# A change to a kernel

A Trainium2 kernel in raw Bass. Each change is traced through the code before it is run; then its result is given, and at the end why.

## The inputs

From the reference program:

~~~python
D_MODEL = 1024
BATCH = 1
SEQ = 256
DEPTH = 2
D_FF = 2816
N_EVEN = (DEPTH + 1) // 2
N_ODD = DEPTH // 2
N_ADA = 9
EPS = 1e-6
NEG_INF = -1e30
Q_BLOCK = 128
CONV_WIDTH = 512
CONV_GROUPS = 8
CONV_TAPS = 3
MLA_HEADS = 8
MLA_NOPE = 64
MLA_ROPE = 32
MLA_V = 64
Q_LORA = 256
KV_LORA = 128
ROPE_THETA = 10000.0
HY_IN = 3 * CONV_WIDTH + Q_LORA + KV_LORA + MLA_ROPE
HY_MIX = CONV_WIDTH + MLA_HEADS * MLA_V
NSA_HEADS = 16
NSA_KV_HEADS = 2
NSA_GROUP = NSA_HEADS // NSA_KV_HEADS
NSA_DK = 64
CMP_BLOCK = 32
CMP_STRIDE = 16
CMP_HID = 128
SLC_BLOCK = 64
N_SEL = 8
WINDOW = 512
FORCE_SCORE = 1e4
NSA_KV_W = 2 * NSA_KV_HEADS * NSA_DK
NSA_IN = NSA_HEADS * NSA_DK + 3 * NSA_KV_W + 3 * NSA_HEADS
N_MIXERS = 2
CONV_WIDTH_2 = 31
N_HEADS = 8
HEAD_DIM = 64
QK_WIDTH = N_HEADS * 2 * HEAD_DIM
V_WIDTH = N_HEADS * 2 * HEAD_DIM
RMS_EPS = 1e-6
SUBLN_EPS = 1e-5
LN_EPS = 1e-5
N_CONV_LAYERS = (DEPTH + 1) // 2
N_ATTN_LAYERS = DEPTH // 2
_drawn_inputs = setup_inputs
def setup_inputs(seed=0):
    out = dict(first_inputs(seed))
    for name, value in second_inputs(seed + 1).items():
        if name != "x":
            out[name + "_2"] = value
    return out
def setup_inputs(seed=0):
    import zlib
    import numpy as np
    out = dict(_drawn_inputs(seed))
    spreads = {}
    factors = {'norm_g': 3.615,
     'hy_q_norm': 8.0,
     'hy_kv_norm': 8.0,
     'nsa_cmp_pe': 21.264,
     'nsa_gate_b': 23.262,
     'attn_lambda_q1_2': 6.694,
     'attn_lambda_q2_2': 3.944,
     'conv_b_pw1_2': 2.667,
     'conv_ln_b_2': 2.809}
    for name, (base, spread) in spreads.items():
        noise = np.random.default_rng([zlib.crc32(name.encode()), seed]).standard_normal(out[name].shape)
        drawn = base * np.exp(spread * noise) if base else spread * noise
        out[name] = __import__('jax').numpy.asarray(drawn.astype(out[name].dtype))
    for name, factor in factors.items():
        out[name] = (out[name] * factor).astype(out[name].dtype)
    return out
~~~

## The kernel

This version passes the check below. Parts that the changes do not touch are left out, as marked.

~~~python
import math
from contextlib import ExitStack
from itertools import groupby
import numpy as np
import concourse.bass as bass
from concourse import mybir
F32 = mybir.dt.float32
F32R = mybir.dt.float32r
BF16 = mybir.dt.bfloat16
I32 = mybir.dt.int32
ALU = mybir.AluOpType
ACT = mybir.ActivationFunctionType
AXX = mybir.AxisListType.X
P = 128
T = 256
TT = T // P
D = 1024
KD = D // P
FF = 2816
STEP = 2 * P
NSTEP = FF // STEP
SLAB = 2048
EPS = 1e-6
DVE_TAPS = 20
NADA = 9
PAIR = 4
# ... lines 27 to 31 left out
def inv_freq():
    half = 16
    return (np.float32(10000.0) ** (-np.arange(half, dtype=np.float32) / np.float32(half))).astype(np.float32)
VEC = {}
def _columns():
    at = 0
# ... lines 38 to 66 left out
    def take(self, name, n=1):
        v = self.get(name, 0)
        self[name] = v + n
        return v
def program(nc, x_in, pos_in, vec_in, con_in, ada_in, stream_in, out):
    ctx = ExitStack()
    with ctx:
        def sb(name, shape, dt=F32):
            return ctx.enter_context(nc.sbuf_tensor(name, shape, dt))
        def ps(name, shape):
            return ctx.enter_context(nc.psum_tensor(name, shape, F32))
        def sem(name):
            return ctx.enter_context(nc.semaphore(name))
# ... lines 80 to 85 left out
        hf = sb("hf", [P, KD, T])
# ... lines 87 to 95 left out
        root = sb("root", [P, TT])
        var = sb("var", [P, 8])
        vec = sb("vec", [P, NVEC])
        cact = sb("cact", [P, 8])
        mod = sb("mod", [P, 2 * NADA * KD])
# ... lines 101 to 106 stand in the diff
        ident_b = sb("ident_b", [P, P], BF16)
        causal_b = sb("causal_b", [P, P], BF16)
        dist_b = sb("dist_b", [P, TT, T], BF16)
        cmp_b = sb("cmp_b", [P, TT, NCMP], BF16)
# ... lines 111 to 116 left out
        vt = sb("vt", [P, TT, D])
        ot = sb("ot", [P, TT, D])
# ... lines 119 to 121 left out
        sums = sb("sums", [P, 3, 8])
        rec = sb("rec", [P, 8])
        gates = sb("gates", [P, TT, 48])
        Y = ps("Y", [P, KD, T])
        AB = ps("AB", [P, 2, 512])
        M = ps("M", [P, 512])
# ... lines 128 to 143 left out
        sq_ready = sem("sq_ready")
        pair_ready = sem("pair_ready")
        y_ready = sem("y_ready")
        stat_ready = sem("stat_ready")
        root_ready = sem("root_ready")
        rstd_ready = sem("rstd_ready")
# ... lines 150 to 157 left out
        dve_link = sem("dve_link")
# ... lines 159 to 173 left out
        p_ready = sem("p_ready")
        t_ready = sem("t_ready")
# ... lines 176 to 182 stand in the diff
        ot_ready = sem("ot_ready")
        turned = sem("turned")
# ... lines 185 to 201 left out
        def v(name, i=0, n=1, rows=slice(None)):
            at = VEC[name][0] + i
            return vec[rows, at:at + n]
        def modv(layer, j, k=0, n=1):
            at = (layer * NADA + j) * KD + k
# ... lines 207 to 213 left out
        for n in range(6):
            layer, j = divmod(n, 3)
            plan.append(("norm", n))
# ... lines 217 to 219 left out
        for n in range(6):
            layer, j = divmod(n, 3)
            plan.append(("norm", 6 + n))
# ... lines 223 to 225 left out
        NSLAB = sum({"ffn": 3 * NSTEP, "hybrid": 14, "nsa": 16, "conformer": 12, "diff": 16}.get(kind, 0)
                    for kind, *_ in plan)
        SQ_DONE, n_sq = {}, 0
        for kind, *a in plan:
            if kind in ("norm", "final", "conformer") or kind == "add" and a[0] >= 6:
                n_sq += KD
            elif kind == "hybrid":
                n_sq += 3
            if kind == "norm":
                SQ_DONE[a[0]] = n_sq
        ADA_FFN = {0: (4, 10), 1: (16, 10), 2: (26, 8), 3: (34, 2)}
        ADA_MIX = (14, 15)
        LEAD = {"mla": 1, "nsa": 2, "diff": 2}
        def score_bank(g, lead):
            b = g % (lead + 1)
            return Y[:, 2 * b:2 * b + 2, :].rearrange("p k t -> p (k t)") if b < 2 else AB[:, 0, :]
        def turn_bank(G):
            return Y[:, 4 + 2 * (G % 2):6 + 2 * (G % 2), :].rearrange("p k t -> p (k t)")
        def out_bank(bt):
            return M if bt % 2 == 0 else N
# ... lines 246 to 249 left out
        blocks = [hf[:, 2 * kv:2 * kv + 2, :].rearrange("p k t -> p (k t)")[:, 0:32 * NCMP] for kv in range(2)]
# ... lines 251 to 255 left out
        def mla_groups():
            gs = []
            for t in range(TT):
# ... lines 259 to 267 left out
        def nsa_groups():
            gs, bt = [], 0
            for t in range(TT):
                for g in range(2):
                    for branch in range(3):
# ... lines 273 to 283 left out
                        else:
                            nk = (t + 1) * P
                            for h in range(0, 8, 2):
# ... lines 287 to 292 left out
                                at = (branch - 1) * P + g * 64
# ... lines 294 to 318 left out
        def result_bank(eng, c, n, b):
            last = c["slab"] - c["ahead"] - 1
            if n % 3 == 1:
                j = last - 3 + b
                eng.wait_ge(used[j % 3], j // 3 + 1)
            elif b < 3:
                eng.wait_ge(y_ready, 3 * (n // 3 * 2 + n % 3 // 2) + b + 1)
            else:
                eng.wait_ge(used[last % 3], last // 3 + 1)
        @block.sync
        def _(sp):
# ... lines 330 to 343 left out
            def begin():
# ... lines 345 to 348 left out
                sp.dma_start(hf[:, :, :].rearrange("p k t -> p (k t)")[:, 0:NCON], con_in).then_inc(con_loaded, 16)
# ... lines 350 to 398 left out
        def _(pe):
# ... lines 400 to 410 left out
            def begin():
                pe.wait_ge(const_ready, 1)
                cols(0)
                stat_tree(hf)
                for q in range(1, 4):
                    cols(q)
            def sums(parts, ones_):
                for i, (done, n, sq) in enumerate(parts):
                    pe.wait_ge(done, n)
                    for t in range(TT):
                        mm = nc.tensor.matmul(M[:, t:t + 1], sq[:, t * P:(t + 1) * P], ones_[:, 0:1],
                                              start=(i == 0 and t == 0), stop=(i == len(parts) - 1),
                                              skip_group_check=True)
                mm.then_inc(stat_ready, 1)
            def spread():
                pe.wait_ge(root_ready, TT * c.take("stat") + TT)
                for t in range(TT):
                    mm = nc.tensor.matmul(N[:, t * P:(t + 1) * P], root[:, t:t + 1].to_broadcast([P, P]),
                                          ident[:, :], start=True, stop=True)
                mm.then_inc(rstd_ready, 1)
            def stat(n_chunks, ones_, base=0):
                s0 = c.take("sq", n_chunks)
# ... lines 433 to 441 stand in the diff
                    c.take("sq", KD)
                elif n >= 6:
                    stat(KD, ones[1024])
                elif n:
                    stat_tree(hf)
# ... lines 447 to 449 left out
            def up(ab, slot, between=None):
                for cc in range(2):
                    if cc and between:
                        between()
                    for k in range(KD):
                        at = k * 2 * P + cc * P
                        mm = mm3(AB[:, ab, cc * T:(cc + 1) * T], hi[slot][:, at:at + P], lo[slot][:, at:at + P],
                                 h_hi[:, k, :], h_lo[:, k, :], k == 0, k == KD - 1)
                mm.then_inc(used[slot], 1)
            def by_chunk(banks):
                js = [c.take("slab") for _ in banks]
                for k in range(KD):
                    wait_h(k)
                    for j, bank in zip(js, banks):
# ... lines 464 to 466 left out
                        for cc in range(2):
                            at = k * 2 * P + cc * P
# ... lines 469 to 473 left out
            def down(slot, t_hi=g_hi, t_lo=g_lo, first=False, last=False):
                for n in range(KD):
                    for cc in range(2):
                        at = cc * D + n * P
# ... lines 478 to 483 left out
            def ffn(f):
                q0, n_ada = ADA_FFN.get(f, (0, 0))
                g0 = c.take("g", NSTEP)
# ... lines 487 to 495 left out
                pe.wait_ge(glo_done, g0 + 1)
                down(ring[2][0], first=True)
                def steps(lo_i, hi_i, ada):
                    with pe.Fori(lo_i, hi_i) as i:
# ... lines 500 to 502 left out
                        pe.wait_ge(gf_done, i + g0)
# ... lines 504 to 507 left out
                        pe.wait_ge(glo_done, i + g0)
# ... lines 509 to 516 left out
                pe.wait_ge(glo_done, g0 + NSTEP)
# ... lines 518 to 538 left out
            def features(outs, paced=False):
                w_hi, w_lo, done = slab()
                for cc in range(2):
                    for k in range(KD):
                        if paced and cc == 0:
                            wait_h(k)
                        at = k * 2 * P + cc * P
# ... lines 546 to 560 left out
            def turn(n_chunks):
                for m in range(n_chunks // 2):
                    bank = result((h_ready, c["h"] + KD - n_chunks + 2 * m + 2))
                    for cc in range(2):
                        for t in range(TT):
                            at = (2 * m + cc) * P
# ... lines 567 to 569 left out
            def attention(groups, lead, beside=None):
                g0 = c.take("grp", len(groups))
# ... lines 572 to 583 left out
                def transposes(g):
# ... lines 585 to 589 left out
                    for u in range(len(gr["units"])):
                        for t in range(gr["tiles"]):
                            at = u * gr["room"] + t * P
# ... lines 593 to 620 left out
            def hybrid():
# ... lines 622 to 633 left out
                for h in range(0, 8, 2):
                    outs = halves(result("a", "d"))
                    for cc in range(2):
                        for r in range(2):
                            at = r * D + (h + cc) * P
# ... lines 639 to 642 left out
                for h in range(0, 8, 2):
                    outs = halves(result("a"))
                    for cc in range(2):
                        at = (h + cc) * P
# ... lines 647 to 649 left out
                for t in range(TT):
                    bank = result("d")
                    vh, vl = (s_[:, 0:8 * P].rearrange("p (h n) -> p h n", h=8)[:, :, 64:128] for s_ in (w_hi, w_lo))
# ... lines 653 to 718 left out
            def diff():
# ... lines 720 to 726 left out
                nc.tensor.matmul(bank[:, 0:2], ones[128][:, :], small[:, 4:6], start=True, stop=True
# ... lines 728 to 731 left out
                pe.wait_ge(ot_ready, TT)
                turn(8)
                out_product()
            steps = {"begin": begin, "norm": norm, "ffn": ffn, "add": add, "final": final, "hybrid": hybrid, "nsa": nsa,
                     "conformer": conformer, "diff": diff}
            for kind, *a in plan:
                if kind in steps:
                    steps[kind](*a)
        @block.gpsimd
# ... lines 741 to 755 stand in the diff
                        pool.wait_ge(dw_part, k - 1)
                    n = TAPS - taps_dve[k]
# ... lines 758 to 761 left out
            for kind, *a in plan:
                if kind == "conformer":
                    diagonals()
                if kind == "norm" and a[0] >= 6:
                    c.take("sq", KD)
                elif kind in ("norm", "final", "conformer"):
                    tree(hf)
                elif kind == "add" and a[0] >= 6:
                    tree(ysq)
                elif kind == "hybrid":
                    c.take("sq", 3)
        @block.scalar
        def _(act):
            c = Count()
            def link(ins):
                act_n = c.take("link") + 1
                ins.then_inc(act_link, 1)
                act.wait_ge(act_link, act_n)
            def split(slot, n):
                if not isinstance(n, int) or n:
                    act.wait_ge(used[slot], n)
                act.wait_ge(raw_in[slot], n * 16 + 16)
                nc.scalar.activation(hi[slot][:, :], raw[slot][:, :], ACT.Copy).then_inc(hi_done[slot], 1)
            def next_slab():
                if c.get("ahead", 0):
                    c["ahead"] -= 1
                else:
                    j = c.take("slab")
                    split(j % 3, j // 3)
# ... lines 791 to 795 left out
            def begin():
                act.wait_ge(vec_loaded, 16)
                nc.scalar.activation(cact[:, :], v("c", 0, 8), ACT.Silu).then_inc(act_ready, 1)
# ... lines 799 to 805 stand in the diff
                        act.wait_ge(x_new, c["x_new"] - KD + k + 1)
                    nc.scalar.activation(hf[:, k, :], x[:, k, :], ACT.Square).then_inc(sq_ready, 1)
            def rope_tables():
                act.wait_ge(rope_in, 1)
                nc.scalar.activation(sin_, qT[:, 1, :], ACT.Sin, scale=small[:, 3:4])
                nc.scalar.activation(cos_, qT[:, 3, :], ACT.Sin).then_inc(rope_ready, 1)
            def norm(n):
                c.take("hh", KD)
                if n in DEFERRED:
                    g = pre_gain(n)
                    for k in range(KD):
                        act.wait_ge(x_new, c["x_new"] - KD + k + 1)
                        nc.scalar.activation(h_hi[:, k, :], x[:, k, :], ACT.Copy, scale=g[:, k:k + 1]
                                             ).then_inc(hh_ready, 1)
                        nc.scalar.activation(hf[:, k, :], x[:, k, :], ACT.Square).then_inc(sq_ready, 1)
                    return
# ... lines 822 to 827 stand in the diff
                        nc.scalar.activation(h_hi[:, k, :], hf[:, k, :], ACT.Identity,
                                             bias=modv(n // 3, 3 * (n % 3), k)).then_inc(hh_ready, 1)
                    else:
                        nc.scalar.activation(h_hi[:, k, :], hf[:, k, :], ACT.Copy).then_inc(hh_ready, 1)
            def g_split(g, to=g_hi):
                act.wait_ge(gf_done, g + 1)
                nc.scalar.activation(to[:, :], gf[:, :], ACT.Copy).then_inc(ghi_done, 1)
            def ffn(f):
                g0 = c.take("g", NSTEP)
# ... lines 837 to 842 left out
                (sa, na), (sb_, nb), (sw, nw) = step_slots(j0)
# ... lines 844 to 850 left out
                def step(i, a_bank, slot_b, n_b, first=False, a=True):
                    if first:
                        split(sb_, i + nb)
                    silu_of(i + (g0 - 1), a_bank, slot_b, n_b)
                    if not first:
                        split(sb_, i + nb)
                    split(sw, i + nw)
                    g_split(i + (g0 - 1))
                    if a:
                        split(sa, i + (na + 1))
# ... lines 861 to 863 left out
                step(NSTEP - 1, AB[:, A, :], sb_, NSTEP - 1 + nb, a=False)
                j = c["slab"] - 2
# ... lines 866 to 871 stand in the diff
                if n >= 6:
                    for b in range(KD // 2):
                        result_bank(act, c, n, b)
# ... lines 875 to 893 stand in the diff
            def ready(j):
                j += c["base"]
# ... lines 896 to 907 left out
            def attention(groups, lead, beside=None):
                g0 = c.take("grp", len(groups))
                b0 = c.take("batch", groups[-1]["batch"] + 1)
                for s_, gr in enumerate(groups):
                    G, bt = g0 + s_, b0 + gr["batch"]
# ... lines 913 to 917 left out
                    for u in range(len(gr["units"])):
                        at = u * gr["room"]
                        ins = nc.scalar.activation(
                            pr[:, G % 3, at:at + gr["nk"]], score_bank(s_, lead)[:, at:at + gr["nk"]], ACT.Exp,
                            bias=nmax[:, G % 4, u:u + 1], accum_out=sums[:, bt % 3, gr["sums"] + u:gr["sums"] + u + 1])
# ... lines 923 to 925 left out
            def turn(n_chunks, gain_=None, first=0):
                for m in range(n_chunks // 2):
                    bk = bank()
                    act.wait_ge(turned, c.take("turned") + 1)
                    for cc in range(2):
                        k = first + 2 * m + cc
                        scale = 1.0 if gain_ is None else gain_
                        nc.scalar.activation(h_hi[:, k, :], halves(bk)[cc], ACT.Copy, scale=scale
                                             ).then_inc(hh_ready, 1)
            def hybrid():
# ... lines 936 to 939 left out
                for n, (to, k1) in enumerate(((0, 2), (2, 1))):
# ... lines 941 to 944 left out
                    for k in range(k1):
                        nc.scalar.activation(hf[:, to + k, :], vt[:, n, k * T:(k + 1) * T], ACT.Square
                                             ).then_inc(sq_ready, 1)
# ... lines 948 to 955 left out
                nc.scalar.activation(z_hi[:, 0:T], hf[:, 3, :], ACT.Copy).then_inc(lat_hi, 1)
                def copy_u(n, j):
# ... lines 958 to 960 left out
                    nc.scalar.activation(silu[:, (n % 2) * T:(n % 2 + 1) * T], bank()[:, 0:T], ACT.Copy
# ... lines 962 to 965 left out
                for h in range(0, 8, 2):
                    passing() if h < 6 else ready(5)
                    read(nc.scalar.activation(qT[0:64, h:h + 2, :].rearrange("p h t -> p (h t)"), bank()[0:64, :],
                                         ACT.Copy))
                next_slab()
                for h in range(0, 8, 2):
                    passing()
                    read(nc.scalar.activation(kT[0:64, h:h + 2, :].rearrange("p h t -> p (h t)"), bank()[0:64, :],
                                         ACT.Copy))
# ... lines 975 to 980 left out
                act.wait_ge(yc_done, 2)
                ready(9)
# ... lines 983 to 988 stand in the diff
                start_mixer()
                for _ in range(3):
                    next_slab()
                for j in range(4):
                    ready(j)
                    read(nc.scalar.activation(qT[:, 2 * j:2 * j + 2, :].rearrange("p k t -> p (k t)"), bank(), ACT.Copy,
                                         scale=0.125))
                    next_slab()
                for kv in range(2):
# ... lines 998 to 1001 left out
                    nc.scalar.activation(t3[0:64, :, :], b3[0:64, :, :], ACT.Copy)
                    nc.scalar.activation(t3[64:128, :, 0:T - 1], b3[64:128, :, 1:T], ACT.Copy
# ... lines 1004 to 1006 left out
                for n in range(2):
# ... lines 1008 to 1012 left out
                    read(nc.scalar.activation(k3[64:128, :, 1, :], b3[64:128, :, :], ACT.Copy))
# ... lines 1014 to 1017 left out
                for kv in range(2):
                    act.wait_ge(blk_ready, kv + 1)
                    nc.scalar.activation((g_hi, z_hi)[kv][:, 0:32 * NCMP], blocks[kv], ACT.Copy).then_inc(cmp_hi, 1)
# ... lines 1021 to 1027 left out
                nc.scalar.activation(kcz[0:64, 0, :], bk[0:64, 0:2 * NCMP], ACT.Copy)
                read(nc.scalar.activation(kcz[64:128, 1, :], bk[64:128, 0:2 * NCMP], ACT.Copy))
                passing()
                read(nc.scalar.activation(vcz[0:NCMP, :], bank()[0:NCMP, 0:128], ACT.Copy))
                for _ in range(3):
                    next_slab()
# ... lines 1034 to 1039 stand in the diff
                start_mixer()
                for _ in range(3):
                    next_slab()
                for j in range(8):
# ... lines 1044 to 1046 left out
                    nc.scalar.activation(silu[:, (j % 2) * T:(j % 2 + 1) * T], bank()[:, T:2 * T], ACT.Sigmoid,
                                         bias=v("b_pw1", 8 + j)).then_inc(u_copied, 1)
                    next_slab()
                for k in range(KD):
                    act.wait_ge(cen_ready, k + 1)
                    nc.scalar.activation(hf[:, k, :], qT[:, k, :], ACT.Square).then_inc(sq_ready, 1)
                operand()
                for k in range(KD + 1):
                    if k < KD:
                        act.wait_ge(ln_u, k + 1)
                        nc.scalar.activation(kT[:, k, :], hf[:, k, :], ACT.Silu, bias=v("ln_b", k)).then_inc(ln_silu, 1)
# ... lines 1058 to 1063 stand in the diff
                start_mixer()
                for _ in range(3):
                    next_slab()
                for j in range(4):
                    ready(j)
                    read(nc.scalar.activation(qT[:, 2 * j:2 * j + 2, :].rearrange("p k t -> p (k t)"), bank(), ACT.Copy,
                                         scale=0.125))
                    next_slab()
                act.wait_ge(kt_zeroed, 2)
                for j in range(4, 8):
# ... lines 1074 to 1076 left out
                    nc.scalar.activation(kz[0:64, h:h + 2, 0, :], b3[0:64, :, :], ACT.Copy)
                    read(nc.scalar.activation(kz[64:128, h:h + 2, 1, :], b3[64:128, :, :], ACT.Copy))
                    next_slab()
                for j in range(8, 12):
                    ready(j)
                    at = (j - 8) * 2 * P
                    read(nc.scalar.activation(vt[:, :, at:at + 2 * P], bank().rearrange("p (a b) -> p a b", a=TT), ACT.Copy))
                    next_slab()
                passing()
                nc.scalar.activation(small[:, 6:8], bank()[:, 0:2], ACT.Exp, scale=float(P)).then_inc(lam_exp, 1)
# ... lines 1087 to 1092 stand in the diff
                     "conformer": conformer, "diff": diff}
            for kind, *a in plan:
                if kind in steps:
                    steps[kind](*a)
        @block.vector
        def _(dve):
            c = Count()
            def link(ins):
                n = c.take("link") + 1
                ins.then_inc(dve_link, 1)
                dve.wait_ge(dve_link, n)
            def split(slot, n):
                dve.wait_ge(hi_done[slot], n + 1)
                nc.vector.tensor_tensor(lo[slot][:, :], raw[slot][:, :], hi[slot][:, :].bitcast(F32),
                                        ALU.subtract).then_inc(lo_done[slot], 1)
            def next_slab():
                if c.get("ahead", 0):
                    c["ahead"] -= 1
                else:
                    j = c.take("slab")
                    split(j % 3, j // 3)
# ... lines 1114 to 1131 left out
            def mod_out(q):
                dve.wait_ge(ada_cols, q + 1)
                at = q * PAIR
                b = vec[:, bass.ds(at + VEC["ada_b"][0], PAIR)]
# ... lines 1136 to 1141 stand in the diff
                nc.vector.memset(small[:, :], 0.0)
                nc.vector.memset(zero_b[:, :], 0.0).then_inc(const_ready, 1)
# ... lines 1144 to 1147 left out
                con = hf[:, :, :].rearrange("p k t -> p (k t)")
# ... lines 1149 to 1151 left out
                nc.vector.tensor_copy(dist_b[:, :, :].rearrange("p a b -> p (a b)"),
                                      con[:, CON["dist"]:CON["dist"] + TT * T])
                nc.vector.tensor_copy(cmp_b[:, :, :].rearrange("p a b -> p (a b)"),
                                      con[:, CON["cmp"]:CON["cmp"] + TT * NCMP])
# ... lines 1156 to 1160 left out
                rstd_of(EPS, copy=False)
# ... lines 1162 to 1197 left out
            def root_of(eps, scale=None):
                dve.wait_ge(stat_ready, c.take("stat") + 1)
                vh, tmp = var[:, 0:TT], var[:, TT:2 * TT]
                link(nc.vector.tensor_scalar(vh, M[:, 0:TT], eps, -0.5, ALU.add, ALU.mult))
                link(nc.vector.tensor_scalar(root[:, :].bitcast(I32), vh.bitcast(I32), -0.5, RSQRT_SEED,
                                             ALU.mult, ALU.add))
                for step in range(3):
                    for t in range(TT):
                        y = root[:, t:t + 1]
                        nc.vector.scalar_tensor_tensor(tmp[:, t:t + 1], y, y, vh[:, t:t + 1], ALU.mult, ALU.mult
                                                       ).then_inc(dve_link, 1)
                    at = c.take("link", TT)
                    last = step == 2 and scale is None
                    for t in range(TT):
                        y = root[:, t:t + 1]
                        dve.wait_ge(dve_link, at + t + 1)
                        nc.vector.scalar_tensor_tensor(y, tmp[:, t:t + 1], 1.5, y, ALU.add, ALU.mult
                                                       ).then_inc(root_ready if last else dve_link, 1)
                    if not last:
                        dve.wait_ge(dve_link, c.take("link", TT) + TT)
                if scale is not None:
# ... lines 1219 to 1224 stand in the diff
                if copy:
                    link(nc.vector.tensor_copy(rstd[:, :], N[:, 0:T]))
            def low_half(n, k):
                dve.wait_ge(hh_ready, c["hh"] + k + 1)
                nc.vector.scalar_tensor_tensor(h_lo[:, k, :], x[:, k, :], pre_gain(n)[:, k:k + 1],
                                               h_hi[:, k, :].bitcast(F32), ALU.mult, ALU.subtract).then_inc(h_ready, 1)
            def square_sum(n):
                dve.wait_ge(sq_ready, SQ_DONE[n])
                nc.vector.tensor_reduce(rstd[:, :], hf[:, :, :].rearrange("p k t -> p t k"), AXX, ALU.add
                                        ).then_inc(acc_ready, 1)
            def norm(n):
                if n in DEFERRED:
                    c.take("hh", KD)
# ... lines 1238 to 1244 left out
                                                        v("norm_g", n * KD, KD), ALU.add, ALU.mult))
                    g = gain[:, :]
# ... lines 1247 to 1253 stand in the diff
                for k in range(KD + 1):
                    if k < KD:
                        nc.vector.scalar_tensor_tensor(hf[:, k, :], x[:, k, :], g[:, k:k + 1], N[:, 0:T],
                                                       ALU.mult, ALU.mult).then_inc(u_ready, 1)
                    if k:
                        j = k - 1
                        dve.wait_ge(hh_ready, hh0 + k)
                        if n < 6:
                            ins = nc.vector.scalar_tensor_tensor(
                                h_lo[:, j, :], hf[:, j, :], modv(n // 3, 3 * (n % 3), j),
                                h_hi[:, j, :].bitcast(F32), ALU.add, ALU.subtract)
                        else:
                            ins = nc.vector.tensor_tensor(h_lo[:, j, :], hf[:, j, :], h_hi[:, j, :].bitcast(F32),
# ... lines 1267 to 1284 left out
            def gate_lo(g, to_hi=g_hi, to_lo=g_lo):
                dve.wait_ge(ghi_done, g + 1)
                nc.vector.tensor_tensor(to_lo[:, :], gf[:, :], to_hi[:, :].bitcast(F32), ALU.subtract
                                        ).then_inc(glo_done, 1)
            def ffn(f):
                q0, n_ada = ADA_FFN.get(f, (0, 0))
                a0 = c.take("ada0", n_ada)
                g0 = c.take("g", NSTEP)
# ... lines 1293 to 1295 left out
                if f >= 4:
                    root_of(EPS)
                j0 = c.take("slab", 3 * NSTEP - 4) - 1
                (sa, na), (sb_, nb), (sw, nw) = step_slots(j0)
                if f == 0:
                    rope_angles()
                def step(i, a_bank, b_bank, slot_b, n_b, out_, mac_, a, first=False):
                    if first:
                        split(sb_, i + nb)
                    if first and f >= 4:
                        dve.wait_ge(rstd_ready, c["stat"])
                        link(nc.vector.tensor_copy(rstd[:, :], N[:, 0:T]))
                    if f >= 4:
                        gate_scaled(i + (g0 - 1), a_bank, b_bank, slot_b, n_b)
                    else:
# ... lines 1311 to 1324 stand in the diff
                    with dve.Fori(run[0], run[-1] + 1) as i:
                        step(i, AB[:, A, :], AB[:, B, :], sb_, i + nb, *flags)
                j = c["slab"] - 2
                if f >= 4:
                    gate_scaled(g0 + NSTEP - 1, AB[:, A, :], AB[:, B, :], j % 3, j // 3 + 1)
                else:
                    gate_mul(g0 + NSTEP - 1, AB[:, B, :])
                next_slab()
                gate_lo(g0 + NSTEP - 1, z_hi, z_lo)
# ... lines 1334 to 1338 left out
            def add(n):
                c.take("x_new", KD)
                half = 0.5 if n % 3 != 1 else 1.0
                if n < 6:
                    dve.wait_ge(ada_mod, c["mod"])
                    g_src = modv(n // 3, 3 * (n % 3) + 2, 0, KD)
                else:
                    l, j = divmod(n - 6, 3)
# ... lines 1347 to 1356 stand in the diff
                    for k in range(KD):
                        if k % 2 == 0:
                            result_bank(dve, c, n, k // 2)
# ... lines 1360 to 1367 stand in the diff
                        nc.vector.tensor_tensor(hf[:, k, :], hf[:, k, :], N[:, 0:T], ALU.mult).then_inc(dve_link, 1)
                        c.take("link")
                    if 1 <= k <= KD:
                        dve.wait_ge(dve_link, c["link"] - (1 if k < KD else 0))
                        nc.vector.tensor_tensor(x[:, k - 1, :], x[:, k - 1, :], hf[:, k - 1, :], ALU.add
                                                ).then_inc(x_new, 1)
                    if n + 1 in DEFERRED and k >= 2:
# ... lines 1375 to 1381 stand in the diff
                                                       ALU.mult, ALU.mult).then_inc(x_new, 1)
                    if k >= 1:
# ... lines 1384 to 1395 left out
            def reciprocals(bt, n):
                link(nc.vector.tensor_scalar(rec[:, 0:n], sums[:, bt % 3, 0:n], 1e-20, None, ALU.max))
                link(nc.vector.reciprocal(rec[:, 0:n], rec[:, 0:n]))
            def attention(groups, lead, batch, beside=None):
                n = len(groups)
                g0 = c.take("grp", n)
                b0 = c.take("batch", groups[-1]["batch"] + 1)
                for s_ in range(n + lead + 2):
# ... lines 1404 to 1419 left out
                    if s_ >= lead + 2:
                        g = s_ - lead - 2
                        if g == n - 1 or groups[g + 1]["batch"] != groups[g]["batch"]:
                            dve.wait_ge(pv_done, g0 + g + 1)
# ... lines 1424 to 1527 left out
            def nsa():
# ... lines 1529 to 1535 left out
                for kv in range(2):
# ... lines 1537 to 1540 left out
                    for half in range(2):
                        at = kv * 32 + half * 16
# ... lines 1543 to 1596 left out
            def conformer():
# ... lines 1598 to 1602 left out
                def taps(j):
                    n = taps_dve[j]
                    for tap in range(n):
                        for k in (j, j + 1):
                            src = upad[:, k, tap:tap + T]
                            at = c.take("link")
# ... lines 1609 to 1611 left out
                            else:
                                dve.wait_ge(dve_link, at - 1)
                                ins = nc.vector.scalar_tensor_tensor(qT[:, k, :], src, v("w_dw", tap * KD + k),
                                                                     qT[:, k, :], ALU.mult, ALU.add)
                            ins.then_inc(dve_link, 1)
                    dve.wait_ge(dve_link, c["link"])
                    for k in (j, j + 1):
                        dve.wait_ge(dw_part, 2 * (k // 2) + 2)
                        nc.vector.tensor_tensor(qT[:, k, :], qT[:, k, :], Y[:, k, :], ALU.add).then_inc(dw_done, 1)
# ... lines 1621 to 1646 left out
            def diff():
# ... lines 1648 to 1659 left out
                def head_norms(t):
                    sq = hf[:, 4 * t:4 * t + 4, :].rearrange("p k t -> p (k t)")
# ... lines 1662 to 1718 left out
        for half in range(2):
# ... lines 1720 to 1750 left out
        for half in range(2):
# ... lines 1752 to 1803 left out
~~~

## The check

Each version is built for the chip and then run in the instruction-level simulator with its race detector on. The run must end, and the outputs must be finite and agree with the reference within bounds. A version can fail by a data race, a semaphore race, a deadlock, NaN or inf, wrong values, a read of memory that it has not written, or a refusal by the build. The simulator fills memory that was never written with NaN and refuses most reads of bytes that still belong to an earlier tile.

## Change 1, to the kernel above

~~~diff
--- before.py
+++ after.py
@@ -101,6 +101,7 @@
         gain = sb("gain", [P, KD])
         gate = sb("gate", [P, KD])
         gate_bias = sb("gate_bias", [P, KD])
+        eps_ = sb("eps", [P, 2])
         ident = sb("ident", [P, P])
         ones = {n: sb(f"ones{n}", [P, P]) for n in (1024, 256, 128)}
         one = sb("one", [P, 2])
@@ -176,7 +177,7 @@
         pt_ready = sem("pt_ready")
         pv_done = sem("pv_done")
         o_read = sem("o_read")
-        gate_done = sem("gate_done")
+        sqrt_ready = sem("sqrt_ready")
         yg_ready = sem("yg_ready")
         acc_ready = sem("acc_ready")
         up_scaled = sem("up_scaled")
@@ -433,9 +434,10 @@
                 sums([(sq_ready, s0 + k + 1, hf[:, base + k, :]) for k in range(n_chunks)], ones_)
                 spread()
             def stat_tree(sq):
-                s0, p0 = c.take("sq", KD), c.take("pair", 4)
-                sums([(pair_ready, p0 + 3, sq[:, 0, :]), (pair_ready, p0 + 4, sq[:, 4, :]),
-                      (sq_ready, s0 + 7, sq[:, 6, :]), (sq_ready, s0 + 8, sq[:, 7, :])], ones[1024])
+                s0, p0 = c.take("sq", KD), c.take("pair", 3)
+                sums([(sq_ready, s0 + 5, sq[:, 4, :]), (sq_ready, s0 + 6, sq[:, 5, :]),
+                      (pair_ready, p0 + 3, sq[:, 0, :]), (sq_ready, s0 + 7, sq[:, 6, :]),
+                      (sq_ready, s0 + 8, sq[:, 7, :])], ones[1024])
                 spread()
             def norm(n):
                 if n in DEFERRED:
@@ -741,15 +743,13 @@
         def _(pool):
             c = Count()
             def tree(sq):
-                s0, p0 = c.take("sq", KD), c.take("pair", 4)
+                s0, p0 = c.take("sq", KD), c.take("pair", 3)
                 pool.wait_ge(sq_ready, s0 + 2)
                 nc.gpsimd.tensor_tensor(sq[:, 0, :], sq[:, 0, :], sq[:, 1, :], ALU.add).then_inc(pair_ready, 1)
                 pool.wait_ge(sq_ready, s0 + 4)
                 nc.gpsimd.tensor_tensor(sq[:, 2, :], sq[:, 2, :], sq[:, 3, :], ALU.add).then_inc(pair_ready, 1)
                 pool.wait_ge(pair_ready, p0 + 2)
                 nc.gpsimd.tensor_tensor(sq[:, 0, :], sq[:, 0, :], sq[:, 2, :], ALU.add).then_inc(pair_ready, 1)
-                pool.wait_ge(sq_ready, s0 + 6)
-                nc.gpsimd.tensor_tensor(sq[:, 4, :], sq[:, 4, :], sq[:, 5, :], ALU.add).then_inc(pair_ready, 1)
             def diagonals():
                 for k in range(KD):
                     if k >= 2:
@@ -799,7 +799,13 @@
                 act.wait_ge(x_loaded, 16)
                 act.wait_ge(const_ready, 2)
                 squares()
+                c.take("stat")
                 ahead(1)
+            def deviation():
+                act.wait_ge(stat_ready, c.take("stat") + 1)
+                nc.scalar.activation(root[:, :], M[:, 0:TT], ACT.Sqrt, bias=eps_[:, 0:1]).then_inc(sqrt_ready, 1)
+            def sqrt_table():
+                nc.scalar.activation(eps_[:, 1:2], eps_[:, 0:1], ACT.Sqrt)
             def squares():
                 for k in range(KD):
                     if c.get("x_new"):
@@ -822,6 +828,7 @@
                 u0 = c.take("u", KD)
                 if n:
                     squares()
+                    deviation()
                 for k in range(KD):
                     act.wait_ge(u_ready, u0 + k + 1)
                     if n < 6:
@@ -866,6 +873,9 @@
                 silu_of(g0 + NSTEP - 1, AB[:, A, :], j % 3, j // 3 + 1)
                 next_slab()
                 g_split(g0 + NSTEP - 1, z_hi)
+                if f >= 4:
+                    c.take("stat")
+                sqrt_table()
                 ahead()
             def add(n):
                 c.take("x_new", KD)
@@ -875,19 +885,12 @@
                         for k in (2 * b, 2 * b + 1):
                             bias = v("b_pw2", k) if n == 7 else 0.0
                             nc.scalar.activation(ysq[:, k, :], Y[:, k, :], ACT.Square, bias=bias).then_inc(sq_ready, 1)
-                        if b == 0:
-                            act.wait_ge(gate_done, n - 5)
-                        for k in (2 * b, 2 * b + 1):
-                            if n == 7:
-                                nc.scalar.activation(hf[:, k, :], Y[:, k, :], ACT.Identity, scale=gate[:, k:k + 1],
-                                                     bias=gate_bias[:, k:k + 1]).then_inc(yg_ready, 1)
-                            else:
-                                nc.scalar.activation(hf[:, k, :], Y[:, k, :], ACT.Copy, scale=gate[:, k:k + 1]
-                                                     ).then_inc(yg_ready, 1)
+                    deviation()
             def final():
                 for k in range(KD):
                     act.wait_ge(x_new, c["x_new"] - KD + k + 1)
                     nc.scalar.activation(hf[:, k, :], x[:, k, :], ACT.Square).then_inc(sq_ready, 1)
+                deviation()
                 c.take("x_new", KD)
             def start_mixer():
                 c["base"] = c["slab"] - c["ahead"]
@@ -983,6 +986,8 @@
                 for k in range(4):
                     nc.scalar.activation(h_hi[:, k, :], hf[:, 4 + k, :], ACT.Copy).then_inc(hh_ready, 1)
                 turn(4, first=4)
+                c.take("stat", 2)
+                sqrt_table()
                 next_slab()
                 ahead()
             def nsa():
@@ -1034,6 +1039,7 @@
                 attention(nsa_groups(), LEAD["nsa"])
                 operand()
                 turn(8)
+                sqrt_table()
                 next_slab()
                 ahead()
             def conformer():
@@ -1058,6 +1064,8 @@
                     if k:
                         act.wait_ge(ln_silu, k)
                         nc.scalar.activation(h_hi[:, k - 1, :], kT[:, k - 1, :], ACT.Copy).then_inc(hh_ready, 1)
+                c.take("stat")
+                sqrt_table()
                 next_slab()
                 ahead()
             def diff():
@@ -1087,6 +1095,7 @@
                 attention(diff_groups(), LEAD["diff"])
                 operand()
                 turn(8, gain_=gain[:, 0:1])
+                sqrt_table()
                 next_slab()
                 ahead()
             steps = {"begin": begin, "norm": norm, "ffn": ffn, "add": add, "final": final, "hybrid": hybrid, "nsa": nsa,
@@ -1136,6 +1145,7 @@
                 nc.vector.tensor_tensor(mod[:, bass.ds(at, PAIR)], M[:, 0:PAIR], b, ALU.add).then_inc(ada_mod, 1)
             def begin():
                 nc.vector.memset(one[:, :], 1.0)
+                nc.vector.memset(eps_[:, :], EPS)
                 for n, t in ones.items():
                     nc.vector.memset(t[:, :], 1.0 / n)
                 nc.vector.memset(pr[:, :, :], 0.0)
@@ -1219,6 +1229,23 @@
                     for t in range(TT):
                         nc.vector.tensor_scalar(root[:, t:t + 1], root[:, t:t + 1], scale, None, ALU.mult
                                                 ).then_inc(root_ready, 1)
+            def root_of_sqrt():
+                dve.wait_ge(stat_ready, c.take("stat") + 1)
+                vh, tmp = var[:, 0:TT], var[:, TT:2 * TT]
+                link(nc.vector.tensor_scalar(vh, M[:, 0:TT], EPS, -0.5, ALU.add, ALU.mult))
+                dve.wait_ge(sqrt_ready, c.take("sqrt") + 1)
+                link(nc.vector.reciprocal(root[:, :], root[:, :]))
+                for t in range(TT):
+                    y = root[:, t:t + 1]
+                    nc.vector.scalar_tensor_tensor(tmp[:, t:t + 1], y, y, vh[:, t:t + 1], ALU.mult, ALU.mult
+                                                   ).then_inc(dve_link, 1)
+                at = c.take("link", TT)
+                for t in range(TT):
+                    y = root[:, t:t + 1]
+                    dve.wait_ge(dve_link, at + t + 1)
+                    nc.vector.scalar_tensor_tensor(y, tmp[:, t:t + 1], 1.5, y, ALU.add, ALU.mult
+                                                   ).then_inc(root_ready, 1)
+                dve.wait_ge(rstd_ready, c["stat"])
             def rstd_of(eps, scale=None, copy=True):
                 root_of(eps, scale)
                 dve.wait_ge(rstd_ready, c["stat"])
@@ -1247,7 +1274,7 @@
                 else:
                     g = pre_gain(n)
                 if n:
-                    rstd_of(EPS, copy=False)
+                    root_of_sqrt()
                 u0 = c.take("u", KD)
                 hh0 = c.take("hh", KD)
                 c.take("h", KD)
@@ -1311,14 +1338,14 @@
                         gate_mul(i + (g0 - 1), b_bank)
                     if not first:
                         split(sb_, i + nb)
+                    split(sw, i + nw)
+                    gate_lo(i + (g0 - 1))
                     if out_:
                         mod_out(i + (q0 - 2))
+                    if a:
+                        split(sa, i + (na + 1))
                     if mac_:
                         mac(0, i + (q0 - 1), i + (a0 - 1))
-                    split(sw, i + nw)
-                    gate_lo(i + (g0 - 1))
-                    if a:
-                        split(sa, i + (na + 1))
                 step(1, y_bank(0), y_bank(1), (j0 - 1) % 3, (j0 - 1) // 3 + 1, False, n_ada > 0, True, first=True)
                 for flags, run in groupby(range(2, NSTEP), lambda i: (i <= n_ada + 1, i <= n_ada, i < NSTEP - 1)):
                     run = list(run)
@@ -1347,10 +1374,7 @@
                     g_src = v("mix_post", l * KD, KD) if j == 1 else v("ffn_post", (2 * l + j // 2) * KD, KD)
                 if n == 7:
                     link(nc.vector.tensor_scalar(gate[:, :], g_src, half, None, ALU.mult))
-                    nc.vector.tensor_tensor(gate_bias[:, :], gate[:, :], v("b_pw2", 0, KD), ALU.mult
-                                            ).then_inc(gate_done, 1)
-                elif n >= 6:
-                    nc.vector.tensor_scalar(gate[:, :], g_src, half, None, ALU.mult).then_inc(gate_done, 1)
+                    link(nc.vector.tensor_tensor(gate_bias[:, :], gate[:, :], v("b_pw2", 0, KD), ALU.mult))
                 else:
                     link(nc.vector.tensor_scalar(gate[:, :], g_src, half, None, ALU.mult))
                 if n < 6:
@@ -1360,8 +1384,14 @@
                         nc.vector.scalar_tensor_tensor(x[:, k, :], Y[:, k, :], gate[:, k:k + 1], x[:, k, :],
                                                        ALU.mult, ALU.add).then_inc(x_new, 1)
                     return
-                rstd_of(EPS, copy=False)
                 yg0 = (n - 6) * KD
+                for k in range(KD):
+                    if k % 2 == 0:
+                        result_bank(dve, c, n, k // 2)
+                    nc.vector.tensor_scalar(hf[:, k, :], Y[:, k, :], gate[:, k:k + 1],
+                                            gate_bias[:, k:k + 1] if n == 7 else None, ALU.mult,
+                                            *([ALU.add] if n == 7 else [])).then_inc(yg_ready, 1)
+                root_of_sqrt()
                 for k in range(KD + 2):
                     if k < KD:
                         dve.wait_ge(yg_ready, yg0 + k + 1)
@@ -1375,7 +1405,7 @@
                         low_half(n + 1, k - 2)
             def final():
                 c.take("x_new", KD)
-                rstd_of(EPS, copy=False)
+                root_of_sqrt()
                 for k in range(KD + 1):
                     if k < KD:
                         nc.vector.scalar_tensor_tensor(x[:, k, :], x[:, k, :], v("final_g", k), N[:, 0:T],
~~~

### Trace

**Step 1. Hunks in order.**
- New SBUF `eps_` [P, 2]. Semaphore `gate_done` goes and `sqrt_ready` comes.
- PE `stat_tree`: five parts instead of four, three `pair` counts instead of four.
- Pool `tree`: the add of chunks 4 and 5 is dropped.
- ACT: `deviation` reads M and `eps_`, and writes `root`. `sqrt_table` writes `eps_[:, 1:2]`. `stat` counts are added in begin, ffn f >= 4, hybrid and conformer. The gate product leaves ACT `add`.
- DVE: `eps_` memset, `root_of_sqrt`, and a new order in the ffn `step`. `add` writes `hf` itself from Y, `gate` and `gate_bias`.

**Step 2. The tree.** Pool increments `pair_ready` three times: chunks 0+1, chunks 2+3, then 0+2 after `wait_ge(pair_ready, p0 + 2)`. PE waits `p0 + 3` for `sq[:, 0, :]`. For the first tree p0 = 0 and the values are 1, 2, 3; the next has p0 = 3 and ends at 6. PE reads chunk 4 at `s0 + 5`, 5 at `s0 + 6`, 6 at `s0 + 7` and 7 at `s0 + 8`. Chunks 0 to 3 come through the tree, so all eight are summed once. Pool no longer writes chunk 4, so PE's direct read meets no writer. `start` is true only at i = 0, t = 0. It clears M's bits, column 1 then overwrites, and later parts accumulate. The new first part does not alter that.

**Step 3. Who orders `root`?** ACT waits `stat_ready` and writes `root[:, :]`. The last reader was the previous `spread` on PE, issued before the `sums` whose last matmul increments `stat_ready`. The Trainium skill's TensorE page states that matmuls complete in program order, so that read is over. The last DVE write was before `root_ready`, which that spread waited for. DVE then waits `sqrt_ready` at `c.take("sqrt") + 1` before `reciprocal(root)`. Each `deviation` must therefore pair with one `root_of_sqrt`: norm with n nonzero and not deferred, add n >= 6, and final. All three pair in the printed lines.

**Step 4. Do the `stat` counts agree on ACT?** PE increments once per `sums`. Begin has one on PE, DVE `rstd_of` takes one, and ACT takes one. Norm 0 takes none on ACT or DVE. Norm 1 thus waits at a count above the begin and ffn stats. An ffn with f < 4 has none; with f >= 4 DVE calls `root_of(EPS)` and ACT takes one at the end. ACT calls no `deviation` between the deferred norm and that take, so a late take does no harm. Hybrid squares two groups (2 chunks, 1 chunk), matching `c.take("stat", 2)`. Conformer squares KD chunks once, matching one take. Nsa and diff show no squares feeding `sq_ready`. The DVE bodies of conformer and diff are largely left out, so their `stat` takes cannot be confirmed.

**Step 5. Is M still held when ACT reads it?** PE may overwrite M only after `spread`, which waits `root_ready`. DVE reaches those increments only after `sqrt_ready`, so ACT's read is ordered before the next write. ACT and DVE do read M's same bank together after `stat_ready`. The PSUM page says that a read against a read on one bank and quadrant raises a collision on hardware. The same applies in `add`: ACT `Square` and DVE `tensor_scalar` both read Y bank b after their own `result_bank`. No wait separates them, so this is a real exposure on silicon. The check names a race detector for accesses. These pairs have no writer among them, so data is not at stake under ordinary race rules. The risk remains open, not closed.

**Step 6. Arithmetic.** ACT gives sqrt(m + eps). The reciprocal y is near (m + eps)^-0.5. `vh` = -0.5(m + eps), `tmp` = y·y·vh, near -0.5, and y·(tmp + 1.5) is one Newton step. The loose table of sqrt is corrected by it: a relative error e becomes about 1.5e². `vh` is linked before use, the reciprocal is linked, and `tmp` at t waits `at + t + 1`. For at = 10 the waits are 11 and 12. The last writes raise `root_ready` by TT = 2, as `TT * c.take("stat") + TT` expects. `dve.wait_ge(rstd_ready, c["stat"])` then guards N.

**Step 7. `eps_`.** DVE writes both columns in `begin` before the memset that increments `const_ready`. ACT's begin waits for `const_ready` 2 before any use. `sqrt_table` writes column 1 only, while every bias reads column 0. Nothing reads column 1. The tensor adds 8 bytes of data per partition, a small growth; the total cannot be formed.

**Step 8. `add` with n >= 6 on DVE.** The gate multiply is linked, and for n = 7 `gate_bias` is linked too, so losing `gate_done` leaves no ACT reader. `tensor_scalar` takes Y from PSUM and two [P, 1] fp32 scalars, writing SBUF: legal. `result_bank(dve, ...)` uses `slab` minus `ahead`, the form that DVE already uses for n < 6. For b = 0, 1, 2, 3 it covers chunks 0 to 7. `yg_ready` rises 8 per add and `yg0 = (n - 6) * KD` is unchanged: n = 6 gives 1..8, n = 11 gives 41..48.

Does the early write of `hf` meet an old reader? After a deferred norm its squares were reduced by DVE. After conformer, ACT's Silu from `hf` reaches DVE through `ln_silu` and `hh_ready`. In the mixers PE's products also precede the result bank waits. Writes to Y come later, after DVE's `x_new` chain, and ACT's Square is ordered by `sq_ready`. The gate product and the statistics no longer wait on each other, so no cycle arises there.

**Step 9. The moved ffn lines.** Could DVE wait in `split(sw)` while PE needs the delayed `mac`? At i = 2, `mod_out(q0)` needs `ada_cols` q0 + 1, whose column input is the `mac` of step 1 (index q0). At i = 6 it needs index q0 + 4, supplied in step 5. The `mac` of the current step feeds only the next step's columns. `split(sw)` depends on PE's previous down, and `gate_lo` on ACT's `g_split`, which ACT issues after its own split. `split(sa)` depends on an up whose bank the step's gate has already read. `mod_out` remains before `mac`, protecting the partial buffer. At i = NSTEP - 1 the flags drop `a`, whatever `n_ada` is. PE's lines 500 to 516 are left out, so the place of `cols` is not visible; these indices suggest no cycle.

**Step 10. Deadlock around `deviation`.** In norm ACT has issued all eight squares before waiting, so Pool and PE can finish. In add all eight `ysq` squares come first as well. Final is the same. DVE produces `u_ready` only after `sqrt_ready`, and ACT needs it only afterwards.

**Step 11. Weighing.** Counts, coverage and arithmetic close on the printed lines. The riskiest new access is ACT's read of M and write of `root`, closed by `dve.wait_ge(sqrt_ready, c.take("sqrt") + 1)` before `root_ready`. What remains is the concurrent ACT and DVE reading of one PSUM bank (M, Y), if the check counts that as a conflict, and then the hidden `stat` takes and PE's `cols` position. The forecast is a pass, with B the likeliest failure.

Verdict before the run: it passes the check (chance of passing: 73 in 100).

### Result

The version failed with a data race.

~~~text
PsumBankConflict: PSUM bank conflict (core 0): Activation READ(M) and the earlier DVE READ(M) both use PSUM bank 6, partitions 0-31, and nothing orders them: the earlier instruction is DVE instruction #256 and engine Activation is only synchronized with DVE instructions through #254.
Prior Instruction I-11506 : DVE TensorScalarPtr wait:S[stat_ready]>=2 out=[dt.float32@var_set:[[8, 128], [1, 2]]] in=[dt.float32@M_set:[[512, 128], [1, 2]], 0.000001, -0.5] op0=AluOpType.add reverse0=False op1=AluOpType.mult reverse1=False apply_transpose=False is_tensor_scalar_addr=False is_scalar_tensor_tensor=False is_tensor_tensor_scan=False negate_second_output=False  update:S[dve_link]++1
Current Instruction I-9569 : ACT Activation wait:S[stat_ready]>=2 out=[dt.float32@root_set:[[2, 128], [1, 2]]] in=[dt.float32@M_set:[[512, 128], [1, 2]], dt.float32@eps_set:[[2, 128], [1, 1]], 1, 0] func=ActivationFunctionType.Sqrt  update:S[sqrt_ready]++1
~~~

## Trying a fix

Step 5 already found this. ACT's `Sqrt` and DVE's `TensorScalarPtr`, both at `stat_ready` >= 2, read M in PSUM bank 6, partitions 0-31; ACT's knowledge stops at DVE #254, before #256. A repair must order both M and the Y pairs in `add`.

~~~diff
--- before.py
+++ after.py
@@ -227,6 +227,8 @@
         NSLAB = sum({"ffn": 3 * NSTEP, "hybrid": 14, "nsa": 16, "conformer": 12, "diff": 16}.get(kind, 0)
                     for kind, *_ in plan)
-        SQ_DONE, n_sq = {}, 0
+        SQ_DONE, SQ_ADD, n_sq = {}, {}, 0
         for kind, *a in plan:
+            if kind == "add":
+                SQ_ADD[a[0]] = n_sq
             if kind in ("norm", "final", "conformer") or kind == "add" and a[0] >= 6:
                 n_sq += KD
@@ -1233,6 +1235,6 @@
                 dve.wait_ge(stat_ready, c.take("stat") + 1)
                 vh, tmp = var[:, 0:TT], var[:, TT:2 * TT]
+                dve.wait_ge(sqrt_ready, c.take("sqrt") + 1)
                 link(nc.vector.tensor_scalar(vh, M[:, 0:TT], EPS, -0.5, ALU.add, ALU.mult))
-                dve.wait_ge(sqrt_ready, c.take("sqrt") + 1)
                 link(nc.vector.reciprocal(root[:, :], root[:, :]))
                 for t in range(TT):
@@ -1389,4 +1391,5 @@
                     if k % 2 == 0:
                         result_bank(dve, c, n, k // 2)
+                        dve.wait_ge(sq_ready, SQ_ADD[n] + k + 2)
                     nc.vector.tensor_scalar(hf[:, k, :], Y[:, k, :], gate[:, k:k + 1],
                                             gate_bias[:, k:k + 1] if n == 7 else None, ALU.mult,
~~~

`sqrt_ready` now orders ACT's read of M before DVE's. In `add`, DVE reads each Y bank only after both of its squares. `SQ_ADD` records the planned count before each add, so the waits are base + 2, 4, 6 and 8. No cycle appears, because ACT's squares need nothing from DVE's product. The risks are a wrong square count from a left-out plan entry, or a `stat` or `hf` fault in left-out mixer lines. A pass is likely. Chance of passing: 80 in 100.

The patched version passed the check.

The run confirms that nothing else on these paths trips the check; the patched version was not run on a chip. The patch orders the reads in both places. The message names only the pair on M; that the Y pairs were unordered too is read from the printed lines, since no run had the M hunk without the Y hunk. It gives up only the unordered overlap of the two readers of M and of each Y bank. DVE's `stat_ready` and `result_bank` waits stay, implied by the new ones. The gate product remains on DVE.

## Why change 1 failed

The deciding rule is that no two engines may access one PSUM bank and quadrant unordered, read against read included; the check enforces it and the Trainium skill's PSUM page states it. Before the change DVE alone read M for the statistic, and ACT alone read Y in `add` for n >= 6.

A chip is exposed too: the page measured ScalarE-read with VectorE-read raising `PSUM_COLLISION`, with mostly wrong data, when accesses overlap. How often these short reads overlap was not measured.

The trace in hindsight. Step 5 found the exact pair, and the Y pair as well, and cited the page that forbids them, then discounted both with "These pairs have no writer among them, so data is not at stake under ordinary race rules". That was assumed: the PSUM page says that colliding readers mostly get wrong data, and the run reports the bank conflict as a data race. The printed order left nothing between the two reads of M, so step 11 should have forecast a failure instead of making it hang on whether the check counts such a pair. The `sqrt_ready` wait that step 11 names does close ACT's read of M against PE's next write, and its write of `root` against DVE's use. It does not order DVE's own read of M, which in the failing version comes before that wait.

Step 8 checked old readers of `hf` when the product moved to DVE, but did not weigh the new sharing of Y that step 5 had named.

To carry over. When a change gives a second engine a read of a PSUM bank in the same quadrant, look for a wait, or a chain of waits, that orders the two reads themselves. One semaphore that releases both is no order, and read against read is a conflict when nothing orders them.
